# A change to a kernel

A Trainium2 kernel in raw Bass. Each change is traced through the code before it is run; then its result is given, and at the end why.

## The inputs

From the reference program:

~~~python
D_MODEL = 1024
BATCH = 1
SEQ = 512
DEPTH = 2
N_MIXERS = 2
N_HGRN_LAYERS = (DEPTH + 1) // 2
N_DSA_LAYERS = DEPTH // 2
HGRN_EXPAND = 128
HGRN_HEADS = D_MODEL // HGRN_EXPAND
HGRN_DK = HGRN_EXPAND
HGRN_DV = D_MODEL // HGRN_HEADS
HGRN_CHUNK = 32
ATT_HEADS = 16
ATT_HEAD_DIM = D_MODEL // ATT_HEADS
ATT_KV_HEADS = 2
ATT_GROUP = ATT_HEADS // ATT_KV_HEADS
IDX_HEADS = 8
IDX_HEAD_DIM = 64
TOPK_MAX = 256
Q_BLOCK = 128
DSA_SPLITS = (ATT_HEADS * ATT_HEAD_DIM, ATT_KV_HEADS * ATT_HEAD_DIM, ATT_KV_HEADS * ATT_HEAD_DIM,
              IDX_HEADS * IDX_HEAD_DIM, IDX_HEAD_DIM, IDX_HEADS)
DSA_IN_WIDTH = sum(DSA_SPLITS)
REL_BUCKETS = 32
REL_MAX_DIST = 128
D_FF = 2816
CONV_WIDTH = 3
EPS = 1e-6
NEG_BIG = -1e30
TINY = 1e-30
N_MIXERS_2 = 3
GRID_W = 64
N_HEADS = 16
HEAD_DIM = D_MODEL // N_HEADS
N_KV_HEADS = 4
ROPE_THETA = 10000.0
HY_ORDER = 2
HY_EMB_DIM = 33
HY_FILTER_WIDTH = 64
HY_FAST_DECAY = 0.3
HY_SLOW_DECAY = 1.5
HY_TARGET = 1e-2
S5_GROUP = 16
def setup_inputs(seed=0):
    out = dict(first_inputs(seed))
    for name, value in second_inputs(seed + 1).items():
        if name != "x":
            out[name + "_2"] = value
    return out
def setup_inputs(seed=0):
    import zlib
    import numpy as np
    out = dict(_drawn_inputs(seed))
    spreads = {}
    factors = {'rel_bias': 4.501,
     'ffn_conv_b': 3.834,
     'norm1_g_2': 4.652,
     'norm2_g_2': 6.547,
     'final_g_2': 2.957,
     'attn_q_gain_2': 8.0,
     'attn_k_gain_2': 8.0,
     'hy_conv_b_2': 4.749,
     'hy_f_b1_2': 4.105,
     'hy_f_b2_2': 3.017,
     'hy_f_freq_2': 8.0,
     'ffn_conv_b_2': 8.0}
    for name, (base, spread) in spreads.items():
        noise = np.random.default_rng([zlib.crc32(name.encode()), seed]).standard_normal(out[name].shape)
        drawn = base * np.exp(spread * noise) if base else spread * noise
        out[name] = __import__('jax').numpy.asarray(drawn.astype(out[name].dtype))
    for name, factor in factors.items():
        out[name] = (out[name] * factor).astype(out[name].dtype)
    return out
~~~

## The kernel

This version passes the check below. Parts that the changes do not touch are left out, as marked.

~~~python
import math
from contextlib import ExitStack
import numpy as np
import concourse.bass as bass
from concourse import mybir
F = mybir.dt.float32
R = mybir.dt.float32r
ALU = mybir.AluOpType
ACTF = mybir.ActivationFunctionType
AX_X = mybir.AxisListType.X
MUL, ADD, SUB = ALU.mult, ALU.add, ALU.subtract
L = 512
D = 1024
NT = D // 128
DFF = 2816
CW = 2048
NRAW, NW = 3, 3
# ... lines 18 to 24 left out
GROUPS = ((0, 4), (4, 8), (8, 11))
# ... lines 26 to 62 left out
    at = 0
# ... lines 64 to 73 left out
def shape_constants():
# ... lines 75 to 87 left out
    large = 16 + (np.log(nf / f32(16)) / f32(math.log(8.0)) * f32(16)).astype(np.int32)
    bucket = np.where(dist < 16, dist, np.minimum(large, 31))
    c["onehot"] = (np.arange(32)[:, None] == bucket[None, :]).astype(f32)
    n_freq = 16
    inv = (f32(1.0) / (f32(10000.0) ** (np.arange(n_freq, dtype=f32) / f32(n_freq)))).astype(f32)
    pos = np.arange(L)
    ang = np.concatenate([(pos // 64).astype(f32)[:, None] * inv, (pos % 64).astype(f32)[:, None] * inv], axis=1)
    pair = (np.arange(128) % 64) // 2
    c["cos"] = np.cos(ang).astype(f32)[:, pair].T
    c["sin"] = np.sin(ang).astype(f32)[:, pair].T
    g = np.arange(128) // 64
    c["pairs"] = (g[:, None] == np.arange(2)[None, :]).astype(f32)
    perm = np.zeros((128, 128), f32)
    i = np.arange(0, 128, 2)
# ... lines 102 to 108 stand in the diff
    a2 = (w[:, None] * fr[None, :]).astype(f32)
    z = np.concatenate([tl[:, None], np.cos(a2), -np.sin(a2)], axis=1).astype(f32)
    c["zT"] = z[order].T
    deltas = np.abs(np.linspace(math.log(1e-2) / 1.5, math.log(1e-2) / 0.3, D, dtype=f32))
# ... lines 113 to 122 stand in the diff
    return {k: np.ascontiguousarray(v, dtype=f32) for k, v in c.items()}
class Nothing:
    def then_inc(self, sem, by):
        return self
def nothing(*a, **k):
    return Nothing()
class Eng:
    def __init__(self, e):
        self.e, self.seen = e, {}
    def wait_ge(self, sem, value):
        if self.e is not None and self.seen.get(sem, 0) < value:
            self.seen[sem] = value
            self.e.wait_ge(sem, value)
    @property
    def matmul(self):
        return self.e.matmul if self.e else nothing
# ... lines 139 to 145 left out
    def copy(self):
        return self.e.copy if self.e else nothing
# ... lines 148 to 151 left out
    def tensor_tensor(self):
        return self.e.tensor_tensor if self.e else nothing
    @property
    def tensor_scalar(self):
        return self.e.tensor_scalar if self.e else nothing
# ... lines 157 to 187 left out
    def mark(self, name, *events, by=1):
        self.total[name] = self.total.get(name, 0) + by
        for event in events:
            self.value[event] = (name, self.total[name])
        self.newest[name.split("_")[0]] = (name, self.total[name])
        return (self.handles[name] if self.handles else None), by
    def end(self, engine, stage):
        self.value["end", stage, engine] = self.newest[engine]
    def at(self, *event):
        if self.counted is None:
            return None, 0
        name, value = self.counted[event]
        return self.handles[name], value
def stream_plan(A):
    items = []
    def cols(w, c0, n, k0=0, k1=None):
# ... lines 204 to 206 left out
        placed, at = [], 0
# ... lines 208 to 270 left out
def build(nc, A, out):
    ctx = ExitStack()
    with ctx:
# ... lines 274 to 277 left out
        banks8 = ctx.enter_context(nc.psum_tensor("ps", [128, 8, 512], F))
        ps = [banks8[:, b, :] for b in range(8)]
# ... lines 280 to 282 left out
        ident, ones = sb([128, 128]), sb([128, 128])
# ... lines 284 to 294 left out
        hhf, hlf = sb([128, NT, L]), sb([128, NT, L])
        whf, wlf = ([sb([128, CW]) for _ in range(NW)] for _ in range(2))
# ... lines 297 to 306 left out
        with ExitStack() as st:
            H = Memory()
# ... lines 309 to 372 left out
        fw, iv = items["hy", "fw"], items["hy", "iv"]
        fwm, ivm = (raw[it["r"]][:, :].rearrange("p (k n) -> p k n", n=1024) for it in (fw, iv))
        keep, hold = iv["i"] % NW, (fw["i"] + 2) % NW
        Y.a1, Y.aT, Y.w3 = rb[0][0:64, :], rb[0], rb[1]
        Y.zt = Y.F2[0:33, 0:L]
        Y.Yt = acc4
        Y.y = [t[hold][:, :].rearrange("p (f q c) -> p f q c", f=2, q=4) for t in (whf, wlf)]
        Y.abs = Y.F2[:, :].rearrange("p (w t c) -> p w t c", w=2, t=4)
        Y.sizes = Y.abs[:, 0]
        Y.KK = wlf[keep][:, :].rearrange("p (f q c) -> p f q c", f=2, q=4)
        Y.XX = whf[keep][:, 0:1024].rearrange("p (q c) -> p q c", q=4)
        Y.A4s = [whf[keep][:, 1024:2048].rearrange("p (q c) -> p q c", q=4), Y.A4b[:, :].rearrange("p (q c) -> p q c", q=4)]
        Y.sdz = [t[:, 0:6, :].rearrange("p a l -> p (a l)").rearrange("p (w t c) -> p w t c", w=3, t=4) for t in (hhf, hlf)]
# ... lines 386 to 391 stand in the diff
            return ((4, 5), (6, 7) if name == "KK" and i == 0 else (0, 1))[ft]
        def token_bank(i, half):
# ... lines 394 to 399 stand in the diff
            if n in (0, 1):
                wt = lambda tap, tile: v("cw0", 132 * n + 44 * tap + tile)
                bias = lambda tile: v("cb0", 44 * n + tile)
                return (wt, bias), (lambda tap, tile: wt(tap, AF + tile), lambda tile: bias(AF + tile)), 2
            m = n - 2
            return (lambda tap, tile: v("cw1", 66 * m + 22 * tap + tile), lambda tile: v("cb1", 22 * m + tile)), None, 1
        def taps(dst, src, offset):
            found = []
            for tap in range(3):
                sh = tap - offset
                if sh < 0:
                    found.append((tap, dst[:, -sh:L], src[:, 0:L + sh]))
                elif sh > 0:
                    found.append((tap, dst[:, 0:L - sh], src[:, sh:L]))
            return found
        def alternate(t, n, first, second, step=1):
# ... lines 416 to 425 left out
        mark, at = signals.mark, signals.at
        def pe_program(pe):
            mark, at, end = signals.mark, signals.at, signals.end
            freed = [None] * 8
            def wait_bank(b):
                for event in freed[b] or ():
                    pe.wait_ge(*at(*event))
# ... lines 433 to 445 left out
            def project(sem, key, banks, done, then, tile=None, ready=None, rows=None, cols=(0, 1)):
# ... lines 447 to 454 left out
                for k in rows:
                    for event in ready(k):
                        pe.wait_ge(*at(*event))
                    for j in cols:
                        bk = banks[j]
                        c = slice(128 * j, 128 * j + 128)
                        last = k == it["kt"] - 1
                        m = product(ps[bk][:, :], [((a[:, k, c], b[:, k, c]), tile(k))], k == 0, last)
                        if last:
                            m.then_inc(*mark(sem, done[j], *([("used", key)] if j == 1 else [])))
                            freed[bk] = then[j]
            def project_half(key, j, half, bank, rows, ready, tile=None):
# ... lines 467 to 472 left out
                for k in rows:
                    for event in ready(k):
                        pe.wait_ge(*at(*event))
# ... lines 476 to 478 left out
            def project_tokens(key, c0, n, o, tt, ready):
# ... lines 480 to 482 left out
                for k in range(NT):
                    for event in ready(k):
                        pe.wait_ge(*at(*event))
# ... lines 486 to 513 left out
            def halved_end(sem, r, key, banks, ready, tile, squared):
                kt = items[key]["kt"]
                stage, i = NEXT[r]
                for j in range(2):
                    b = banks[1][j]
                    wait_bank(b)
                    project_half(key, j, 0, b, range(kt), ready, tile).then_inc(*mark(sem, ("res", r, 6 + j, 0)))
# ... lines 521 to 560 left out
            def last_end(sem, key, banks, ready, tile):
                kt = items[key]["kt"]
# ... lines 563 to 608 left out
                                m.then_inc(*mark(sem, done[n][j], *([("used", key)] if j == len(own) - 1 else [])))
# ... lines 610 to 790 left out
            def ffn(n):
# ... lines 792 to 813 left out
                def down(gi):
                    q0, q1 = GROUPS[gi]
                    t0 = 2 * q0
                    last = gi == len(GROUPS) - 1
# ... lines 818 to 976 left out
            def attention():
# ... lines 978 to 1021 left out
                for tt in range(4):
# ... lines 1023 to 1027 left out
                    if c0:
                        m.then_inc(*mark("pe_attn", ("av_mm", half), *([("used", ("attn", "v"))] if half else [])))
# ... lines 1030 to 1052 left out
            def hyena():
                ready = lambda k: [("h", "hy", k, "hi"), ("h", "hy", k, "lo")]
                def filters(i):
                    pe.wait_ge(*at("negated", i))
                    pe.wait_ge(*at("delayed"))
                    for lt in range(4):
                        b = filter_bank(i, lt)
                        wait_bank(b)
                        pe.matmul(ps[b][:, :], Y.aT[:, 128 * lt:128 * lt + 128], Y.w3[:, :], start=True, stop=True).then_inc(
                            *mark("pe_hy", ("filter_mm", i, lt)))
                        freed[b] = [("filter", i, lt)]
                def filter_norm(i):
                    b = norm_bank(i)
                    pe.wait_ge(*at("sizes", i))
                    wait_bank(b)
                    for ct in range(2):
                        for lt in range(2):
# ... lines 1070 to 1089 stand in the diff
                        b = token_bank(i, half)
                        wait_bank(b)
                        for t in range(2):
                            for ct in range(2):
# ... lines 1094 to 1100 stand in the diff
                    pe.wait_ge(*at("raw", ("hy", "iv")))
                    for ft in range(2):
                        pe.wait_ge(*at("folded", i, ft))
                        for ct in range(2):
                            b = 6 + ct
                            cs = slice(128 * ct, 128 * ct + 128)
                            wait_bank(b)
                            for half, (qc, qs) in enumerate(((0, 3), (2, 1))):
# ... lines 1109 to 1112 left out
                            if ft == 1:
                                m.then_inc(*mark("pe_hy", ("out_mm", i, ct), *([("used", ("hy", "iv"))] if i == 7 and ct == 1 else [])))
# ... lines 1115 to 1117 left out
                for c in range(2, 12):
                    project("pe_hy", ("hy", "in", c), ((2, 3), (0, 1))[c % 2], [("u_mm", 2 * c + i) for i in range(2)],
                            [[("u", 2 * c + i)] for i in range(2)], ready=ready)
                    if c in (3, 6):
# ... lines 1122 to 1126 left out
                        else:
                            pe.wait_ge(*at("sine", 0))
                            pe.wait_ge(*at("w2"))
                            m = pe.matmul(ps[4][:, :], Y.w2[:, :], Y.a1, start=True, stop=True)
                        m.then_inc(*mark("pe_hy", ("a_mm", c // 6)))
                        freed[4] = [("a_read", c // 6)]
                    elif c == 7:
                        filters(0)
                    elif c == 9:
# ... lines 1136 to 1156 stand in the diff
                residual("pe_hy", 14, [("hy", "out", j) for j in range(4)], ((2, 3), (4, 5)),
                         lambda k: [("h", "hy_o", k, "hi"), ("h", "hy_o", k, "lo")], amid=(4, lambda: invert(7)))
                end("pe", "hy")
            begin()
            end("pe", "begin")
# ... lines 1162 to 1171 left out
        def act_program(act):
# ... lines 1173 to 1176 left out
            def split(number):
# ... lines 1178 to 1184 left out
                elif it["before"] is not None:
                    act.wait_ge(*at("used", by_number[it["before"]]["key"]))
# ... lines 1187 to 1189 left out
            def rms(dst, bank, n, done, name):
                act.wait_ge(*at(*done))
                act.activation(dst, ps[bank][:, 0:dst.shape[1]], ACTF.Sqrt, bias=eps[:, 0:1], scale=1024.0 / n).then_inc(
# ... lines 1193 to 1234 left out
            def squares(r, j, gain):
                if j == 4:
                    act.activation(warm[:, :], eps[:, :], ACTF.Sqrt).then_inc(*mark("act_stat"))
                for i in ((0, 1) if gain else (0,)):
                    g = v("final_norm", j) if i else 1.0
                    act.wait_ge(*at("x", r, j))
                    dst = (ht if i else sq)[1 if j in (0, 5, 7) else 0]
# ... lines 1242 to 1247 left out
                    act.activation(dst[:, :], x[:, j, :], ACTF.Square, scale=g).then_inc(*mark("act_sq", ("sq", r, i, j)))
# ... lines 1249 to 1294 left out
            def hgrn():
# ... lines 1296 to 1343 left out
                def collect(h, n):
# ... lines 1345 to 1355 left out
                    dst, src = (H.SO[:, 0:512], slice(0, 512)) if n == 8 else (H.SO[:, 512:768], slice(0, 256))
# ... lines 1357 to 1481 left out
            def dsa(before):
# ... lines 1483 to 1491 left out
                act.activation(S.ident[:, :], ident[:, :], ACTF.Copy).then_inc(*mark("act_dsa", ("ident_r",)))
                act.wait_ge(*at("ki_mm"))
                act.copy(S.ki[0:64, :], ps[2][0:64, :]).then_inc(*mark("act_dsa", ("ki",)))
                act.copy(S.relu[0][64:72, :], ps[2][64:72, :]).then_inc(*mark("act_dsa", ("wi_row",)))
                for i in range(2):
                    act.wait_ge(*at("qi_mm", i))
                    act.copy(S.qi[:, i, :], ps[i][:, :]).then_inc(*mark("act_dsa", ("qi", i)))
# ... lines 1499 to 1501 left out
                for n in range(24):
                    if n == 12:
                        for i in range(2):
                            act.wait_ge(*at("qi_mm", 2 + i))
                            act.copy(S.qi[:, 2 + i, :], ps[(3, 7)[i]][:, :]).then_inc(*mark("act_dsa", ("qi", 2 + i)))
# ... lines 1507 to 1514 left out
                act.copy(S.k2[:, 0, :], ps[0][:, :]).then_inc(*mark("act_dsa", ("dk",)))
                act.wait_ge(*at("vt_mm"))
                act.copy(S.P[0][:, :], ps[1][:, :]).then_inc(*mark("act_dsa", ("vt",)))
# ... lines 1518 to 1522 left out
                for c in range(4):
# ... lines 1524 to 1527 left out
                    if c == 0:
                        act.wait_ge(*at("v_turned"))
                        act.copy(S.V[:, :, :].rearrange("p a b -> p (a b)"), ps[7][:, :]).then_inc(*mark("act_dsa", ("dv",)))
# ... lines 1531 to 1550 left out
            def attention(before):
# ... lines 1552 to 1570 left out
                for half in range(2):
                    act.wait_ge(*at("av_mm", half))
                    act.copy(T.V[:, 2 * half:2 * half + 2, :].rearrange("p a b -> p (a b)"), ps[2 + half][:, :]).then_inc(*mark("act_attn", ("av", half)))
# ... lines 1574 to 1589 left out
            def hyena(before):
                fence(before)
                def filter_sizes(i):
                    act.wait_ge(*at("filter", i, 3))
                    if i:
                        act.wait_ge(*at("norm_mm", i - 1))
                        m = act.activation(Y.abs[:, :], Y.sdz[i % 2][:, 0:2], ACTF.Abs)
                    else:
# ... lines 1598 to 1610 stand in the diff
                        if i >= 3:
                            act.wait_ge(*at("XX_mm", i - 2, 1, 1))
                        else:
                            act.wait_ge(*at("used", ("hy", "in", 11 if i else 9)))
                        src = ps[token_bank(i, half)][:, :].rearrange("p (t c) -> p t c", t=2)
                        act.copy(sdz(i, 2)[:, 2 * half:2 * half + 2], src).then_inc(*mark("act_hy", ("z", i, half)))
                def skip(i):
                    o, cq = divmod(i, 4)
                    for ct in range(2):
                        j = 2 * cq + ct
                        act.wait_ge(*at("u_out", j) if o else at("u", j))
                        if i:
                            act.wait_ge(*at("uo", i - 1, ct))
                        act.activation(Y.tv[ct][:, :], Y.u[:, j, :], ACTF.Copy, scale=v("skip", 8 * o + j)).then_inc(*mark("act_hy", ("skip", i, ct)))
                def high(j):
                    act.wait_ge(*at("uo", 4 + j // 2, j % 2))
                    act.wait_ge(*at("XX_mm", 6, 1, 1))
                    act.activation(hh[:, j, :], Y.u[:, j, :], ACTF.Copy).then_inc(*mark("act_h", ("h", "hy_o", j, "hi")))
                for c in range(12):
                    for i in range(2):
                        t, b = 2 * c + i, ((2, 3), (0, 1))[c % 2][i]
                        act.wait_ge(*at("u_mm", t))
                        act.activation(Y.u[:, t, :], ps[b][:, :], ACTF.Identity, bias=v("hy_cb", t), scale=v("hy_cw", 24 + t)).then_inc(
                            *mark("act_hy", ("u_0", t)))
                    if c in (3, 6):
                        act.wait_ge(*at("angle", c // 6))
                        n = (64, 128)[c // 6]
                        act.activation(rb[0][0:n, :], Y.F2[0:n, 1024:1024 + L], ACTF.Sin).then_inc(*mark("act_hy", ("sine", c // 6)))
                    if c < 9:
                        ahead(("hy", "in", c))
                    if c == 8:
                        filter_sizes(0)
# ... lines 1643 to 1660 stand in the diff
                    elif i == 6:
                        for j in range(4):
                            high(j)
                for j in range(4, 8):
                    high(j)
# ... lines 1666 to 1690 left out
        def dve_program(dve):
# ... lines 1692 to 1695 left out
            def step(*name):
                return mark("dve_step", name)
            def split_low(number):
# ... lines 1699 to 1703 left out
                dve.tensor_tensor(wl[w][:, 0:n], raw[it["r"]][:, 0:n], wh[w][:, 0:n].bitcast(F), SUB).then_inc(*mark("dve_lo", ("lo", it["key"])))
# ... lines 1705 to 1708 left out
            def low(dst, src, high, sem, name):
                dve.wait_ge(*at(*name, "hi"))
                dve.tensor_tensor(dst, src, high.bitcast(F), SUB).then_inc(*mark(sem, (*name, "lo")))
# ... lines 1712 to 1780 left out
            def modulated(r, layer, gain, first, then):
                stage, base = NEXT[r][0], 48 * layer + 8 * first
                dve.wait_ge(*at("mod", 2 if layer else 1, ADA[2 if layer else 1][2] - 1))
                dve.tensor_scalar(g1c[:, :], mod[:, base + 8:base + 16], 1.0, None, ADD).then_inc(*step("g1", stage, 0))
                dve.wait_ge(*at("g1", stage, 0))
                dve.tensor_tensor(g1c[:, :], g1c[:, :], v(gain, 8 * layer, 8), MUL).then_inc(*step("g1", stage, 1))
                dve.wait_ge(*at("g1", stage, 1))
                normalise_halves(r, lambda j: g1c[:, j:j + 1], base, then)
            def accumulate(r, j, gain):
                for i in ((0, 1) if gain else (0,)):
                    one, total = ht if i else sq
# ... lines 1792 to 1856 left out
            def hgrn():
# ... lines 1858 to 1877 left out
                def level(h, n):
# ... lines 1879 to 1889 left out
                    if n < 8:
                        dve.wait_ge(*at("level", h, n))
                        both = alternate(H.XP[i], n, 0, L + bl)
# ... lines 1893 to 1947 left out
            def ffn(n, before):
# ... lines 1949 to 1953 left out
                def conv(cv, tile, b, dst, name):
                    dve.wait_ge(*at(name + "_0", n, tile))
                    found = taps(dst, ps[b], offset)
                    for k, (tap, o, i) in enumerate(found):
                        last = k == len(found) - 1
# ... lines 1959 to 2103 left out
            def end_and_modulated():
# ... lines 2105 to 2110 left out
                one, two = (rb[i][:, 0:128] for i in range(2))
# ... lines 2112 to 2114 left out
                dve.tensor_tensor(two, one, ps[OTHER][:, 0:128], MUL).then_inc(*step("mean", "half"))
                dve.wait_ge(*at("mean", "half"))
                dve.tensor_tensor(two, two, one, MUL).then_inc(*mark("dve_stat", ("mean", "attn")))
                dve.wait_ge(*at("rms", "attn"))
                dve.reciprocal(two, two).then_inc(*step("second"))
                dve.wait_ge(*at("second"))
                dve.scalar_tensor_tensor(two, two, 32.0, one, MUL, MUL).then_inc(*mark("dve_stat", ("inverse", "attn")))
# ... lines 2122 to 2126 left out
            def attention(before):
                fence(before)
                waiting = dict(middle=[], end=[])
                def rotate_middle(n):
# ... lines 2131 to 2134 left out
                    else:
# ... lines 2136 to 2138 left out
                        dve.tensor_scalar(nr, r, -4.0, None, MUL).then_inc(*step("minus", n))
# ... lines 2140 to 2147 left out
                    dve.tensor_tensor(T.t2[i][:, :], ps[b2][:, :], T.sin[:, :], MUL).then_inc(*mark("dve_attn", ("rot_sin", n)))
                    dve.tensor_tensor(T.qg[i][:, :], T.qg[i][:, :], T.cos[:, :], MUL).then_inc(*mark("dve_attn", ("rot_cos", n)))
                    dve.wait_ge(*at("rot_cos", n))
                    if n < 2:
                        dve.tensor_tensor(T.t2[i][:, :], T.t2[i][:, :], T.qg[i][:, :], ADD).then_inc(*mark("dve_attn", ("rot_t", n)))
                    else:
                        dve.tensor_tensor(T.q[:, n - 2, :], T.t2[i][:, :], T.qg[i][:, :], ADD).then_inc(*mark("dve_attn", ("rot_t", n), ("rot", n)))
# ... lines 2155 to 2198 left out
            def hyena(before):
# ... lines 2200 to 2204 left out
                def sine(n, bias):
# ... lines 2206 to 2208 left out
                    dve.tensor_scalar(t, ps[4][0:rows, :], bias, v("freq")[0:rows], ADD, MUL).then_inc(*mark("dve_hy", ("a_read", n)))
                    dve.wait_ge(*at("a_read", n))
                    dve.tensor_scalar(k, t, 1.0 / (2 * math.pi), MAGIC, MUL, ADD).then_inc(*step("turns", n, 0))
                    dve.wait_ge(*at("turns", n, 0))
                    dve.tensor_scalar(k, k, -MAGIC, None, ADD).then_inc(*step("turns", n, 1))
                    for c, cst in enumerate((C1, C2, C3)):
                        dve.wait_ge(*at("turns", n, c + 1))
                        dve.scalar_tensor_tensor(t, k, -cst, t, MUL, ADD).then_inc(*step("turns", n, c + 2))
                    dve.wait_ge(*at("turns", n, 4))
                    dve.tensor_scalar(t, t, 3.1415925, -3.1415925, ALU.min, ALU.max).then_inc(*mark("dve_hy", ("angle", n)))
                def filters(i):
                    if i == 0:
                        dve.wait_ge(*at("sine", 1))
                    elif i < 3:
                        dve.wait_ge(*at("used", ("hy", "in", 11)))
# ... lines 2224 to 2226 left out
                    for lt in range(4):
                        b = filter_bank(i, lt)
                        dve.wait_ge(*at("filter_mm", i, lt))
                        if i:
                            m = dve.tensor_tensor(Y.sdz[i % 2][:, 0:2, lt, :], ps[b][:, :].rearrange("p (w c) -> p w c", w=2),
                                                  Y.dec[:, lt:lt + 1, :].broadcast_to([128, 2, 256]), MUL)
                        else:
                            dve.tensor_tensor(sdz(0, 0)[:, lt, :], ps[b][:, 0:256], Y.dec[:, lt, :], MUL).then_inc(*step("filter", 0, lt))
                            m = dve.tensor_tensor(sdz(0, 1)[:, lt, :], ps[b][:, 256:512], Y.dec[:, lt, :], MUL)
                        m.then_inc(*mark("dve_hy", ("filter", i, lt)))
# ... lines 2237 to 2244 stand in the diff
                    dve.reciprocal(Y.inv[:, c], ps[norm_bank(i)][:, 0:2]).then_inc(*mark("dve_hy", ("norm", i)))
# ... lines 2246 to 2263 stand in the diff
                        b, j, t = 6 + ct, 2 * cq + ct, Y.tv[ct]
                        tw = t[:, :].rearrange("p (t two) -> p two t", two=2)
                        dve.wait_ge(*at("skip", i, ct))
                        dve.wait_ge(*at("out_mm", i, ct))
                        dve.wait_ge(*at("inverse_norm", i))
                        c = 2 * (i % 4) + ct
# ... lines 2270 to 2279 stand in the diff
                    Xv, Av = (t.rearrange("p (f w) c -> p f w c", w=2) for t in (XX, A4))
                    kc, ks = (Kv[:, :, w:w + 1, :].broadcast_to([128, 2, 2, 256]) for w in range(2))
                    dve.wait_ge(*at("XX", i, ft, "all"))
                    dve.wait_ge(*at("KK", i, ft, "all"))
                    if i:
                        dve.wait_ge(*at("yt_sin", i - 1, ft))
                    dve.tensor_tensor(Av, Xv, kc, MUL).then_inc(*mark("dve_hy", ("product_c", i, ft)))
                    dve.wait_ge(*at("product_c", i, ft))
                    dve.tensor_tensor(Xv, Xv, ks, MUL).then_inc(*mark("dve_hy", ("product_s", i, ft)))
# ... lines 2289 to 2291 left out
                    dve.tensor_tensor(Y.Yv[:, 0], Av[:, :, 0, :], Xv[:, :, 1, :], SUB).then_inc(*mark("dve_hy", ("yt_cos", i, ft)))
                    dve.tensor_tensor(Y.Yv[:, 1], Av[:, :, 1, :], Xv[:, :, 0, :], ADD).then_inc(*mark("dve_hy", ("yt_sin", i, ft)))
                def folded(i, ft):
# ... lines 2295 to 2298 left out
                    dve.tensor_tensor(UV[:, 0], Y.Yv[:, :, 0, :], Y.Yv[:, :, 1, :], ADD).then_inc(*mark("dve_hy", ("uv", i, ft, 0)))
                    dve.tensor_tensor(UV[:, 1], Y.Yv[:, :, 0, :], Y.Yv[:, :, 1, :], SUB).then_inc(*mark("dve_hy", ("folded", i, ft)))
                for c in range(12):
                    for i in range(2):
                        t, b = 2 * c + i, ((2, 3), (0, 1))[c % 2][i]
                        dve.wait_ge(*at("u_0", t))
                        dve.scalar_tensor_tensor(Y.u[:, t, 1:L], ps[b][:, 0:L - 1], v("hy_cw", t), Y.u[:, t, 1:L], MUL, ADD).then_inc(
                            *mark("dve_hy", ("u_1", t)))
                        dve.wait_ge(*at("u_1", t))
                        dve.scalar_tensor_tensor(Y.u[:, t, 0:L - 1], ps[b][:, 1:L], v("hy_cw", 48 + t), Y.u[:, t, 0:L - 1], MUL, ADD).then_inc(
# ... lines 2309 to 2319 left out
                    elif c == 10:
                        dve.wait_ge(*at("used", ("hy", "in", 10)))
                        for ft in range(2):
                            transform("KK", 0, ft, Y.KK[:, ft])
                dve.wait_ge(*at("used", ("hy", "in", 11)))
# ... lines 2325 to 2376 left out
        def pool_program(pool):
# ... lines 2378 to 2381 left out
            def low(dst, src, high, sem, name):
                pool.wait_ge(*at(*name, "hi"))
                pool.tensor_tensor(dst, src, high.bitcast(F), SUB).then_inc(*mark(sem, (*name, "lo")))
            def low_weight(key):
# ... lines 2386 to 2388 left out
                pool.tensor_tensor(wl[w][:, 0:n], raw[it["r"]][:, 0:n], wh[w][:, 0:n].bitcast(F), SUB).then_inc(*mark("pool_lo", ("lo", it["key"])))
# ... lines 2390 to 2425 left out
                end("pool", "dsa")
            def attention():
                scale("attn", T)
                end("pool", "attn")
            def hyena(before):
# ... lines 2431 to 2439 stand in the diff
            hgrn()
            ffn(0, "hgrn")
            dsa()
            ffn(1, "dsa")
            attention()
# ... lines 2445 to 2447 left out
        def sp_program(sp):
# ... lines 2449 to 2452 left out
            def load(name, dst, src):
                sp.dma_start(dst, src).then_inc(*mark(f"ld_{name}", (name,), by=16))
            def weight(number):
# ... lines 2456 to 2458 left out
                if it["special"]:
                    for event in it["raw_free"]:
                        sp.wait_ge(*at(*event))
# ... lines 2462 to 2506 left out
            w3 = items["hy", "out", 0]["i"]
            sp.wait_ge(*at("spread", "hy", 1))
            for i in range(8):
                o, cq = divmod(i, 4)
                if i:
                    sp.wait_ge(*at("filter_mm", i - 1, 3))
                for d_ in range(2):
                    for twice in range(2):
                        c = 2048 * o + 1024 * d_ + 256 * cq
                        sp.dma_start(Y.w3[64 * d_:64 * d_ + 64, 256 * twice:256 * twice + 256], A["hy_f_w3_2"][0][:, c:c + 256]).then_inc(
# ... lines 2517 to 2519 left out
                sp.dma_start(Y.dec[:, :, :], A["c_decay"][:, :, 256 * cq:256 * cq + 256]).then_inc(*mark("ld_dec", ("dec", i), by=16))
# ... lines 2521 to 2590 left out
~~~

## The check

Each version is built for the chip and then run in the instruction-level simulator with its race detector on. The run must end, and the outputs must be finite and agree with the reference within bounds. A version can fail by a data race, a semaphore race, a deadlock, NaN or inf, wrong values, a read of memory that it has not written, or a refusal by the build. The simulator fills memory that was never written with NaN and refuses most reads of bytes that still belong to an earlier tile. The race detector takes semaphore waits and drains, with what follows from them, as order. Queue order serves between TensorE's matmuls and transposes, except in the row-tile case below; on another engine it does not order a compute instruction's write after an earlier compute instruction's read, whatever the distance. It also counts as data races, when nothing orders them, two engines on one PSUM bank and 32-partition quadrant, reads included; two matmuls from different row tiles of one tiling mode into one bank and quadrant; and two Pool instructions in which different Q7 cores both read or both write the same 16 partitions, the cores being counted from each operand's start partition. A wait on an engine's compute instruction covers its earlier compute instructions. Most reads of SBUF or PSUM bytes last written under another tensor's name are refused, padding included.

## Change 1, to the kernel above

~~~diff
--- before.py
+++ after.py
@@ -102,7 +102,7 @@
     perm[i + 1, i] = -1.0
     perm[i, i + 1] = 1.0
     c["perm"] = perm
-    order = np.concatenate([np.arange(0, L, 2), np.arange(1, L, 2)])
+    order = np.concatenate([np.arange(r, L, 4) for r in (0, 2, 1, 3)])
     tl = np.linspace(0.0, 1.0, L, dtype=f32)
     w = (f32(2.0 * math.pi) * np.arange(L, dtype=f32) / f32(L)).astype(f32)
     fr = np.linspace(1e-4, 15, 16, dtype=f32)
@@ -113,10 +113,15 @@
     decay = np.exp(-tl[:, None] * deltas[None, :]).astype(f32)
     c["decay"] = decay[order].reshape(4, 128, D).transpose(1, 0, 2)
     om = 2 * np.pi * (np.arange(256) + 0.5) / 1024
+    fw = np.zeros((256, 1024))
+    for lt, r in enumerate((0, 2, 1, 3)):
+        phase = np.outer(np.arange(r, L, 4), om[0:128])
+        fw[0:128, 256 * lt:256 * lt + 128], fw[0:128, 256 * lt + 128:256 * lt + 256] = np.cos(phase), np.sin(phase)
+    mirrored = np.outer(np.arange(3, L, 4), om[255:127:-1])
+    fw[128:256, 0:128], fw[128:256, 128:256] = np.cos(mirrored), np.sin(mirrored)
+    c["fw"] = fw.astype(f32)
+    om = np.concatenate([om[0:128], om[255:127:-1]])
     ev, od = np.arange(0, L, 2), np.arange(1, L, 2)
-    fw = np.concatenate([np.cos(np.outer(ev, om)), np.cos(np.outer(od, om)),
-                         np.sin(np.outer(ev, om)), np.sin(np.outer(od, om))], axis=1)
-    c["fw"] = fw.astype(f32)
     iv = np.concatenate([np.cos(np.outer(om, ev)), np.cos(np.outer(om, od)),
                          np.sin(np.outer(om, ev)), np.sin(np.outer(om, od))], axis=1)
     c["iv"] = iv.astype(f32)
@@ -386,6 +391,8 @@
         Y.first = [t.rearrange("p (t c) -> p t c", t=4) for t in (Y.A4b[:, :], acc4[:, :], whf[fw["i"] % NW][:, 0:1024])]
         Y.Yv = Y.Yt[:, :].rearrange("p (w f c) -> p w f c", w=2, f=2)
         Y.ef, Y.tv = [sq[0], sq[1]], [ht[0], ht[1]]
+        Y.even = {"XX": hhf[:, 6:8, :], "KK": hlf[:, 6:8, :]}
+        Y.even_first = whf[keep][:, 0:1024].rearrange("p (a l) -> p a l", a=2)
         def filter_bank(i, lt):
             return ((6, 7, 2, 3) if i else (4, 5, 6, 7))[lt]
         def transform_banks(name, i, ft):
@@ -394,6 +401,8 @@
             return (2 if i else 6) + half
         def norm_bank(i):
             return 2 if i else 4
+        def even_parts(name, i):
+            return Y.even[name] if name == "XX" or i else Y.even_first
         def sdz(i, w):
             return Y.sdz[i % 2][:, w] if i else Y.first[w]
         def conv_weights(n):
@@ -1070,20 +1079,30 @@
                             m = pe.matmul(ps[b][:, ct:ct + 1], Y.sizes[:, lt, 128 * ct:128 * ct + 128], ones[:, 0:1], start=lt == 0, stop=lt == 1)
                     m.then_inc(*mark("pe_hy", ("norm_mm", i)))
                     freed[b] = [("norm", i)]
-                def transform(name, i, ft, srcs):
+                def transform(name, i, srcs):
                     pe.wait_ge(*at("raw", ("hy", "fw")))
-                    for half, b in enumerate(transform_banks(name, i, ft)):
+                    direct, other = (lambda lt, sine: fwm[:, 0, 256 * lt + 128 * sine:256 * lt + 128 * sine + 128]), lambda sine: fwm[:, 1, 128 * sine:128 * sine + 128]
+                    for t in range(2):
+                        b = transform_banks(name, i, t)[0]
                         wait_bank(b)
-                        for q, sc in ((half, srcs[0]), (2 + half, srcs[1])):
-                            cols = slice(256 * q + 128 * ft, 256 * q + 128 * ft + 128)
-                            o = ps[b][:, 0:256] if q < 2 else ps[b][:, 256:512]
-                            for kt in range(2):
-                                m = pe.matmul(o, fwm[:, kt, cols], sdz(i, sc)[:, 2 * half + kt, :], start=kt == 0, stop=kt == 1)
-                        m.then_inc(*mark("pe_hy", (name + "_mm", i, ft, half)))
-                        freed[b] = [(name, i, ft, "even" if half == 0 else "all")]
-                def filter_transform(i, ft):
+                        for sine in range(2):
+                            m = pe.matmul(ps[b][:, 256 * sine:256 * sine + 256], direct(t, sine), sdz(i, srcs[sine])[:, t, :], start=True, stop=True)
+                        m.then_inc(*mark("pe_hy", (name + "_mm", i, t, 0)))
+                        freed[b] = [(name, i, t, "even")]
+                    for ft in range(2):
+                        b = transform_banks(name, i, ft)[1]
+                        wait_bank(b)
+                        for sine in range(2):
+                            one = direct(2, 1 - sine) if ft else direct(2, sine)
+                            three = other(sine) if ft else direct(3, sine)
+                            o = ps[b][:, 256 * sine:256 * sine + 256]
+                            pe.matmul(o, one, sdz(i, srcs[sine])[:, 2, :], start=True, stop=False)
+                            m = pe.matmul(o, three, sdz(i, srcs[sine])[:, 3, :], start=False, stop=True)
+                        m.then_inc(*mark("pe_hy", (name + "_mm", i, ft, 1)))
+                        freed[b] = [(name, i, ft, "all")]
+                def filter_transform(i):
                     pe.wait_ge(*at("filter", i, 3))
-                    transform("KK", i, ft, (0, 1))
+                    transform("KK", i, (0, 1))
                 def tokens(i):
                     cq = i % 4
                     for half in range(2):
@@ -1094,7 +1113,7 @@
                                 j = 2 * cq + ct
                                 pe.wait_ge(*at("u_out", j) if i >= 4 else at("u", j))
                                 m = pe.transpose(ps[b][:, 256 * t + 128 * ct:256 * t + 128 * ct + 128],
-                                                 Y.u[:, j, half + 256 * t:256 * t + 256:2], ident[:, :])
+                                                 Y.u[:, j, half + 2 * t:L:4], ident[:, :])
                         m.then_inc(*mark("pe_hy", ("z_mm", i, half)))
                         freed[b] = [("z", i, half)]
                 def invert(i):
@@ -1136,21 +1155,18 @@
                         filter_norm(0)
                         tokens(0)
                     elif c == 10:
-                        for ft in range(2):
-                            filter_transform(0, ft)
+                        filter_transform(0)
                 filters(1)
                 for i in range(8):
                     for half in range(2):
                         pe.wait_ge(*at("z", i, half))
-                    for ft in range(2):
-                        transform("XX", i, ft, (2, 2))
+                    transform("XX", i, (2, 2))
                     if i < 7:
                         filter_norm(i + 1)
                     if i:
                         invert(i - 1)
                     if i < 7:
-                        for ft in range(2):
-                            filter_transform(i + 1, ft)
+                        filter_transform(i + 1)
                         tokens(i + 1)
                     if i + 2 < 8:
                         filters(i + 2)
@@ -1598,13 +1614,14 @@
                         act.activation(Y.abs[:, 0], sdz(0, 0), ACTF.Abs).then_inc(*mark("act_hy", ("abs_s", 0)))
                         m = act.activation(Y.abs[:, 1], sdz(0, 1), ACTF.Abs)
                     m.then_inc(*mark("act_hy", ("abs", i)))
-                last_all = [None, None]
-                def transform(name, i, ft):
-                    act.wait_ge(*at(name + "_mm", i, ft, 0))
-                    if last_all[ft]:
-                        act.wait_ge(*at(*last_all[ft]))
-                    act.copy(Y.ef[ft][:, :], ps[transform_banks(name, i, ft)[0]][:, :]).then_inc(*mark("act_hy", (name, i, ft, "even")))
-                    last_all[ft] = (name, i, ft, "all")
+                last_parts = [None]
+                def transform(name, i):
+                    for t in range(2):
+                        act.wait_ge(*at(name + "_mm", i, t, 0))
+                        if t == 0 and last_parts[0]:
+                            act.wait_ge(*at(*last_parts[0]))
+                        act.copy(Y.ef[t][:, :], ps[transform_banks(name, i, t)[0]][:, :]).then_inc(*mark("act_hy", (name, i, t, "even")))
+                    last_parts[0] = ("difference", name, i)
                 def tokens(i):
                     for half in range(2):
                         act.wait_ge(*at("z_mm", i, half))
@@ -1643,18 +1660,15 @@
                     elif c == 9:
                         tokens(0)
                     elif c == 10:
-                        for ft in range(2):
-                            transform("KK", 0, ft)
+                        transform("KK", 0)
                 for i in range(8):
-                    transform("XX", i, 0)
+                    transform("XX", i)
                     if i < 7:
                         filter_sizes(i + 1)
-                    transform("XX", i, 1)
+                    if i < 7:
+                        transform("KK", i + 1)
+                        tokens(i + 1)
                     skip(i)
-                    if i < 7:
-                        for ft in range(2):
-                            transform("KK", i + 1, ft)
-                        tokens(i + 1)
                     if i == 5:
                         act.wait_ge(*at("XX_mm", 0, 1, 1))
                         split(items["hy", "out", 0]["i"])
@@ -2237,8 +2251,6 @@
                 def sizes(i):
                     dve.wait_ge(*at("abs", i))
                     dve.tensor_tensor(Y.sizes, Y.abs[:, 0], Y.abs[:, 1], ALU.max).then_inc(*mark("dve_hy", ("sizes_0", i)))
-                    dve.wait_ge(*at("sizes_0", i))
-                    dve.tensor_tensor(Y.sizes[:, 0:2], Y.sizes[:, 0:2], Y.sizes[:, 2:4], ADD).then_inc(*mark("dve_hy", ("sizes", i)))
                 def filter_norm(i):
                     c = slice(2 * (i % 4), 2 * (i % 4) + 2)
                     dve.wait_ge(*at("norm_mm", i))
@@ -2246,18 +2258,25 @@
                     dve.wait_ge(*at("norm", i))
                     dve.tensor_scalar(Y.inv[:, c], Y.inv[:, c], 2.0 ** -9, None, MUL).then_inc(*mark("dve_hy", ("inverse_norm", i)))
                 def transform(name, i, ft, dst):
-                    bB = transform_banks(name, i, ft)[1]
-                    e = Y.ef[ft]
-                    dve.wait_ge(*at(name, i, ft, "even"))
+                    odd = ps[transform_banks(name, i, ft)[1]]
+                    e = even_parts(name, i)[:, ft, :]
+                    dve.wait_ge(*at("difference" if ft else "sum", name, i))
                     dve.wait_ge(*at(name + "_mm", i, ft, 1))
                     if name == "KK":
                         if i:
                             dve.wait_ge(*at("product_s", i - 1, ft))
                     elif ft or i:
                         dve.wait_ge(*at("yt_sin", i if ft else i - 1, 0 if ft else 1))
-                    dve.tensor_tensor(dst[:, 0:2, :].rearrange("p a c -> p (a c)"), e[:, :], ps[bB][:, :], ADD).then_inc(*step(name, "sum", i, ft))
-                    dve.tensor_tensor(dst[:, 2, :], e[:, 0:256], ps[bB][:, 0:256], SUB).then_inc(*step(name, "cos", i, ft))
-                    dve.tensor_tensor(dst[:, 3, :], ps[bB][:, 256:512], e[:, 256:512], SUB).then_inc(*mark("dve_hy", (name, i, ft, "all")))
+                    both = lambda t: t.rearrange("p (a c) -> p a c", a=2)
+                    if ft:
+                        dve.tensor_tensor(dst[:, 0:4:3, :], both(e), both(odd[:, :]), ADD).then_inc(*step(name, "sum", i, ft))
+                        dve.tensor_tensor(dst[:, 2, :], e[:, 0:256], odd[:, 0:256], SUB).then_inc(*step(name, "cos", i, ft))
+                        m = dve.tensor_tensor(dst[:, 1, :], odd[:, 256:512], e[:, 256:512], SUB)
+                    else:
+                        dve.tensor_tensor(dst[:, 0:2, :], both(e), both(odd[:, :]), ADD).then_inc(*step(name, "sum", i, ft))
+                        dve.tensor_tensor(dst[:, 2, :], e[:, 0:256], odd[:, 0:256], SUB).then_inc(*step(name, "cos", i, ft))
+                        m = dve.tensor_tensor(dst[:, 3, :], odd[:, 256:512], e[:, 256:512], SUB)
+                    m.then_inc(*mark("dve_hy", (name, i, ft, "all")))
                 def invert(i):
                     o, cq = divmod(i, 4)
                     for ct in range(2):
@@ -2270,10 +2289,10 @@
                         dve.scalar_tensor_tensor(tw, ps[b][:, :].rearrange("p (two t) -> p two t", two=2), Y.inv[:, c:c + 1], tw, MUL, ADD).then_inc(
                             *mark("dve_hy", ("conv_read", i, ct)))
                         dve.wait_ge(*at("conv_read", i, ct))
-                        g = 8 * (o + 1) + j
-                        dve.wait_ge(*at("u", g))
-                        dve.tensor_tensor(Y.u[:, j, :], t[:, :], Y.u[:, g, :], MUL).then_inc(
-                            *mark("dve_hy", ("uo", i, ct), *([("u_out", j)] if o == 0 else [])))
+                        if i == 7:
+                            g = 8 * (o + 1) + j
+                            dve.wait_ge(*at("u", g))
+                            dve.tensor_tensor(Y.u[:, j, :], t[:, :], Y.u[:, g, :], MUL).then_inc(*mark("dve_hy", ("uo", i, ct)))
                 def products(i, ft):
                     A4, XX = Y.A4s[ft], Y.XX
                     Kv = Y.KK[:, ft].rearrange("p (f w) c -> p f w c", w=2)
@@ -2431,9 +2450,56 @@
                 fence(before)
                 pool.wait_ge(*at("sine", 1))
                 pool.memset(Y.aT[64:128, 0:1], 0.0).then_inc(*mark("pool_hy", ("delayed",)))
+                last = [("delayed",)]
+                def behind(*event):
+                    pool.wait_ge(*at(*last[0]))
+                    last[0] = event
+                def negated(i):
+                    pool.wait_ge(*at("w3", i))
+                    behind("negated", i)
+                    pool.tensor_scalar(Y.w3[64:128, 256:512], Y.w3[64:128, 256:512], -1.0, None, MUL).then_inc(*mark("pool_hy", ("negated", i)))
+                def sizes(i):
+                    pool.wait_ge(*at("sizes_0", i))
+                    behind("sizes", i)
+                    pool.tensor_tensor(Y.sizes[:, 0:2], Y.sizes[:, 0:2], Y.sizes[:, 2:4], ADD).then_inc(*mark("pool_hy", ("sizes", i)))
+                def transform(name, i):
+                    e = even_parts(name, i)
+                    for t in range(2):
+                        pool.wait_ge(*at(name, i, t, "even"))
+                    if name == "KK" and i == 0:
+                        pool.wait_ge(*at("used", ("hy", "in", 10)))
+                    elif i == 0 or (name == "KK" and i == 1):
+                        pool.wait_ge(*at("used", ("hy", "in", 11)))
+                    else:
+                        for ft in range(2):
+                            pool.wait_ge(*at(name, i - 1, ft, "all"))
+                    behind("sum", name, i)
+                    pool.tensor_tensor(e[:, 0, :], Y.ef[0][:, :], Y.ef[1][:, :], ADD).then_inc(*mark("pool_hy", ("sum", name, i)))
+                    behind("difference", name, i)
+                    pool.tensor_tensor(e[:, 1, :], Y.ef[0][:, :], Y.ef[1][:, :], SUB).then_inc(*mark("pool_hy", ("difference", name, i)))
+                def gated(i):
+                    o, cq = divmod(i, 4)
+                    for ct in range(2):
+                        j = 2 * cq + ct
+                        g = 8 * (o + 1) + j
+                        pool.wait_ge(*at("conv_read", i, ct))
+                        pool.wait_ge(*at("u", g))
+                        behind("uo", i, ct)
+                        pool.tensor_tensor(Y.u[:, j, :], Y.tv[ct][:, :], Y.u[:, g, :], MUL).then_inc(
+                            *mark("pool_hy", ("uo", i, ct), *([("u_out", j)] if o == 0 else [])))
+                negated(0)
+                sizes(0)
+                transform("KK", 0)
+                negated(1)
                 for i in range(8):
-                    pool.wait_ge(*at("w3", i))
-                    pool.tensor_scalar(Y.w3[64:128, 256:512], Y.w3[64:128, 256:512], -1.0, None, MUL).then_inc(*mark("pool_hy", ("negated", i)))
+                    transform("XX", i)
+                    if i < 7:
+                        sizes(i + 1)
+                        transform("KK", i + 1)
+                    if i:
+                        gated(i - 1)
+                    if i + 2 < 8:
+                        negated(i + 2)
                 end("pool", "hy")
             begin()
             end("pool", "begin")
~~~

### Trace

1. Hunks in order.
- Constants: `order` becomes residues 0,2,1,3 mod 4. `fw` stays 256×1024 with a new layout. `om` is reordered before `iv`.
- Setup: `Y.even` = `hhf/hlf[:, 6:8, :]`; `Y.even_first` = `whf[keep][:, 0:1024]`; `even_parts`.
- PE: `transform` is rewritten over the same banks; token slices step 4; the calls lose `ft`.
- ACT: `transform` fills both `Y.ef` tiles behind `("difference", …)`; `skip(i)` moves after `tokens(i + 1)`.
- DVE: the second `sizes` add goes; `transform` reads the even parts; `invert` keeps the gate only for i = 7.
- Pool: gains `sizes`, `transform`, `gated`, each behind the previous Pool event.

2. Is the transform algebra right? Row k of tile ft=1 has frequency `om[255-k]` = π/2 − om[k]. For n≡0: cos→cos, sin→−sin. For n≡2: cos→−cos, sin→sin. For n≡1: cos→sin, sin→cos. So ft=1 needs even cos C0−C2 and even sin −(S0−S2). Pool's difference gives (C0−C2, S0−S2), with the sine negated. DVE then writes `dst[:, 0:4:3]` = e+odd: slot 0 is E+O cos, and slot 3 is O−E sin, as the ft=0 branch has in slot 3. Slot 2 is E−O cos; slot 1 is `odd − e` = O+E sin. The signs agree.

3. Are the odd weights right? lt 2 holds residue 1. At ft=1, `direct(2, 1 - sine)` gives sin for the cosine output and cos for the sine output, as step 2 requires. lt 3 uses `other(sine)`, at columns `128 * sine` of `fwm[:, 1]`, filled from `mirrored` with `om[255:127:-1]`, 128 values. The earlier indexing `fwm[:, kt, cols]` fixes k as the 128-row block, so rows 128 to 255 land there. `iv` rows use the reordered `om`, so its second row tile has the same descending frequencies.

4. Do the tokens match? `half + 2 * t` for (0,0),(0,1),(1,0),(1,1) gives starts 0,2,1,3, 128 tokens each, written to `sdz(i,2)[:, 2*half+t]`. `zT` and `decay` use the same `order`. Column 0 of `aT` remains token 0 for the `memset`. The norm sums over all tokens, so its order is immaterial.

5. PSUM. For KK 0 the banks are t=0:4, t=1:6, odd 5 and 7; otherwise 4, 0, 5, 1. Each group closes before the next opens: the even ones are start and stop at once, the odd ones a pair. A second `start=True` in the bank clears bits, not data, as the Trainium skill's PSUM page states, so the finished half survives. Banks 4/6/0 are freed by the ACT event "even", banks 5/7/1 by the DVE event "all"; `wait_bank` precedes every write. ACT and DVE read different banks, and Pool reads none.

6. `Y.ef`: KK 0 writes, then XX 0 waits `("difference","KK",0)`, KK 1 waits `("difference","XX",0)`, and so on to XX 7. Pool reads both tiles before that event, in the same order KK0, XX0, KK1, XX1. Each Pool instruction waits for its predecessor, so the sum is covered as well.

7. `Y.even_first` shares bytes with `Y.XX`. Is DVE's first XX write ordered after its own KK 0 reads? Queue order does not do it, and `("sum","XX",0)` implies nothing about DVE. The line also waits `XX_mm, 0, 0, 1`. Before that matmul PE ran `filters(1)`, whose banks 6,7,2,3 include `wait_bank(7)`, freed by `("KK", 0, 1, "all")`. The chain DVE, PE, DVE orders it.

8. Are those bytes free when Pool writes them? Pool waits `used (hy, in, 10)`. DVE waits the same event before writing `wlf[keep]`, the same slot, and a slot's high half is read no later than by its item's matmuls. Slot numbering itself is in lines left out.

9. `hhf/hlf[:, 6:8]`: `Y.sdz` covers 0:6 only. The first writes wait `used (hy, in, 11)`, past the projections' reads. Later ones wait `(name, i - 1, ft, "all")` for both ft. KK 1 writes `hlf`, fresh at that point. At the end `high(6)` writes `hh[:, 6]`: it waits `uo(7, 0)`, which follows `conv_read`, `out_mm`, `folded(7)` and the products that wait `XX, 7, ft, "all"`. `high(0)` to `high(5)` do not touch 6:8.

10. `sizes`: DVE's max marks `sizes_0`; Pool waits it, adds, marks `sizes`; PE's `filter_norm` waits `sizes`; ACT overwrites `Y.abs` only after `norm_mm(i-1)`. The removed DVE wait guarded only the add that moved.

11. `gated(i)` writes `Y.u[:, j]`. Earlier readers: the transposes (before XX, before `out_mm`) and ACT's `skip(i)`, which DVE awaits before `conv_read`. Pool awaits `conv_read`. `tv` is rewritten by `skip(i+1)` only after `uo(i, ct)`, now a Pool event for i ≤ 6. For i = 7, DVE does it after its own `conv_read` wait. `u_out` for o = 0 is marked by Pool; PE and ACT wait it.

12. Deadlock, first trips. Pool: `negated(0)`, `sizes(0)` (needs abs at c=8), KK 0 (needs ACT at c=10), `negated(1)`. PE: filters(0) at c=7, norm(0) at c=9, KK 0 at c=10, then `filters(1)`. DVE at c=10 waits Pool's sum, which waits ACT and PE only. No ring.

13. Middle trip i=3. ACT: XX 3, abs 4, KK 4, tokens 4, then `skip(3)` waits `uo(2)`. Pool: XX 3, sizes 4, KK 4, `gated(2)`, `negated(5)`. PE: XX 3, norm 4 (Pool sizes 4), invert 2, KK 4, tokens 4 (needs `u_out` 0,1 from `gated(0)`, done in trip 1), then filters 5 on `negated(5)`. `w3` 5 needs `filter_mm(4,3)`, issued at the end of trip 2. `conv_read(2)` needs `skip(2)`, at the end of ACT's trip 2. Had `skip` stayed before KK, ACT would wait `gated`, which waits KK: the move avoids that ring. The DVE loop order, lines 2325 to 2376, is left out. The old ACT order put `skip(i)`, hence DVE's `invert(i-1)`, before KK(i+1), which is compatible.

14. Last trip i=7: Pool does XX 7 and `gated(6)`; ACT's `skip(7)` waits `uo(6)`; DVE gates 7; `high(4..7)` follow. PE's `invert(7)` runs amid the residual, after k's that need only `uo(4)` and `uo(5)`.

15. Operands: Pool takes fp32 SBUF tiles of equal shape at equal partitions; the DVE adds have one SBUF and one PSUM input, so the rule of at most one PSUM tensor holds. `negated` starts at partition 64, so other Q7 cores serve those partitions; `behind` puts a semaphore wait between every two Pool instructions.

16. Weighing: no fault was followed to a failure. The riskiest new access is `Y.even_first` under `Y.XX`, closed by `wait_bank(b)` in `filters(1)` for bank 7. Residual risk lies in the DVE loop and slot numbering left out. The forecast is a pass.

Verdict before the run: it passes the check (chance of passing: 84 in 100).

### Result

The version passed the check. It also gave the right result on a Trainium2 chip.

## Why change 1 passed

A near version deadlocked:

~~~text
DeadlockException: Deadlock detected!
simulate(): machine quiescent with 17 timeline(s) still parked — deadlock:
  core 0 I-21516: parked on SemWait { wait: SyncWait { sync_type: semaphore, id: 158, ant_name: Some("pool_hy"), wait_mode: sem_ge_imm, wait_value: Some(20), wait_reg: None }, receive_overhead_ns: 12 }
  core 0 I-3419: parked on SemWait { wait: SyncWait { sync_type: semaphore, id: 158, ant_name: Some("pool_hy"), wait_mode: sem_ge_imm, wait_value: Some(18), wait_reg: None }, receive_overhead_ns: 8 }
[cut]
~~~

From that version to this one:

~~~diff
--- before.py
+++ after.py
@@ -1666,8 +1666,8 @@
                     if i < 7:
                         filter_sizes(i + 1)
-                    skip(i)
                     if i < 7:
                         transform("KK", i + 1)
                         tokens(i + 1)
+                    skip(i)
                     if i == 5:
                         act.wait_ge(*at("XX_mm", 0, 1, 1))
~~~

The place that could most easily have broken is ACT's order. This change moves the gate for i below 7 from DVE to Pool, where `gated(i - 1)` stands behind `transform("KK", i + 1)`. Pool's KK step waits `pool.wait_ge(*at(name, i, t, "even"))`, and ACT marks that event. ACT's `skip(i)` in turn waits `at("uo", i - 1, ct)`, which Pool now marks. So ACT must make the KK copies before `skip(i)`, and the new order does so.

The near version calls `skip(i)` first. Counting from `("delayed",)` as 1, `("negated", 1)` is 6, `("negated", 2)` is 12, `("sum", "KK", 2)` is 16, `("uo", 0, 0)` is 18 and `("negated", 3)` is 20. The instruction parked on 18 is likely ACT's `skip(1)`. Pool, standing before 16, needs the KK 2 copies that ACT has not reached. The one parked on 20 is likely PE in `filters(3)`, held up behind that ring. `skip(0)` has no such wait, so trip 1 is the first to stall.

The deciding rule comes from the code: each engine runs its program in order, and the waits close a ring. The message confirms the stall; the instruction owners are inferred.

The trace in hindsight. The forecast was right. Step 13 decided it: "Had `skip` stayed before KK, ACT would wait `gated`, which waits KK" is the ring that the near version's run shows. Its example uses trip 3; the stall begins in trip 1, where `skip(1)` needs `uo(0, 0)`. Two sentences are false, though their conclusions stand. Step 7 says that `("sum","XX",0)` implies nothing about DVE: that Pool sum waits ACT's "even" copies, which wait PE's XX 0 matmuls, which PE issues after the `wait_bank(b)` for bank 7 in `filters(1)`, so it orders DVE's KK 0 reads as well. Step 12 says that Pool's KK 0 sum waits ACT and PE only: `behind` also makes it wait `("sizes", 0)`, and that Pool add waits DVE's `sizes_0`, whose place in DVE's program is in left-out lines. Step 8 rested on slot numbering in left-out lines, and step 13 on the left-out DVE loop. The result settles both doubts for this version: neither an early write into the `keep` slot nor a ring through DVE was reported, and the chip also gave the right values.

To carry over. When work moves to another engine's in-order program, list what that engine waits for before it, and check that every engine waiting on the moved result issues its share of those before that wait. Trace the first trip in which the cross-engine wait is active.
